# Two-layer token mixer with product-key expert retrieval over 640 tokens

A Trainium2 kernel in Tile, and a series of changes to it. Each change is traced through the code, then its result is given.

The kernel takes 512 tokens of one sequence and 128 tokens of short sequences through two layers, each a mixer followed by an expert network whose 16 experts per head come from top-16 searches in `select`. The short group and the first 128 long tokens fetch their expert rows with indirect DMAs on the Pool queue (`sparse_peer`), while `dense_peer` runs the other 384 tokens through all 128 blocks of experts with TensorE and multiplies by gates that `found` has stored in the DRAM tile `gd`. Python generators interleave these streams, and `gather` advances the indirect fetches by a set number of steps. Tiles of one tag share the slots that `BUFS` grants, and dependency tracking on tiles supplies the semaphores. `after` and `follow` add scheduling-only edges that hold an instruction behind a marked one.

## The inputs

The reference program's inputs, by name, type and shape:

~~~text
x_prompt: float32 [1, 512, 1024]
x_sample: float32 [8, 16, 1024]
cache_conv: float32 [1, 8, 2, 512]
cache_k: float32 [1, 8, 128, 2, 64]
cache_v: float32 [1, 8, 128, 2, 64]
state_hgrn: float32 [1, 8, 8, 128, 128]
norm_mix: float32 [2, 1024]
norm_ffn: float32 [2, 1024]
even_w_in: float32 [1, 1024, 2304]
even_conv_w: float32 [1, 3, 512]
even_q_gain: float32 [1, 64]
even_k_gain: float32 [1, 64]
even_sinks: float32 [1, 8]
even_w_out: float32 [1, 1024, 1024]
hgrn_w_in: float32 [1, 1024, 4096]
hgrn_lb: float32 [2, 1024]
hgrn_out_gain: float32 [1, 1024]
hgrn_w_out: float32 [1, 1024, 1024]
peer_w_query: float32 [2, 1024, 2048]
peer_sub_keys: float32 [2, 8, 2, 128, 128]
peer_u: float32 [2, 16384, 1024]
peer_v: float32 [2, 16384, 1024]
~~~

## The kernel

This version passes the check below. Parts that the changes do not touch are left out, as marked.

~~~python
from contextlib import ExitStack
import concourse.bass as bass
import concourse.tile as tile
from concourse import mybir
from concourse._compat import with_exitstack
from concourse.masks import make_identity
F32 = mybir.dt.float32
F32R = mybir.dt.float32r
I32 = mybir.dt.int32
U32 = mybir.dt.uint32
U16 = mybir.dt.uint16
AF = mybir.ActivationFunctionType
OP = mybir.AluOpType
AX = mybir.AxisListType
EPS = 1e-6
NEG = -1e30
LOW = -3e38
NG = 6
NZ = 3
PACE = ((4,4,4,0)*10+(4,)*90,(3,))
THR = (1, 1, 1)
GM, GR, GS = ((4,),(1,)*40+(2,)*60), (8,8), (8,8)
KT = (1, 0)
LATER = 1000
ORDER = ('SSPSPSPSPSPPPPPPPPSPSPPPSPSPSPSS','SPPP'*50)
K0, SN = 56, (1,)
PS = 1000
SW2 = [('g', 'g', 'g')]
SB2 = ['s']
SW1, S1T = ('u4', 'uh', 'xa'), ('lay', 'lays', 'lay')
SHARE = (3, 3)
FR = (0, 1)
MK = 1
WB = dict(p=['y0','y1'],r=['y2','y3','s','y5'],o=['y4'])
KB = (0, 40)
LD = (1000, 0)
PO = (0, 1)
PEO = (0, 1)
LG = 4
DEEP = (54, 126)
LW = (1000, 1000)
RS = 0
SUM = dict(s=(None, "xn"), t=("vm", "vm"))
KQ = (-1, -1)
FE = ((12, 5, 72), (12, 5, 82))
class Group:
    def __init__(self, name, x, c0, n, tiles):
        self.name, self.x, self.c0, self.n, self.tiles = name, x, c0, n, tiles
    def xk(self, k):
        return self.x[:, k, self.c0:self.c0 + self.n]
@with_exitstack
def kernel_body(ctx: ExitStack, tc: tile.TileContext, t: dict):
    nc = tc.nc
    V, S, P, T, Y = nc.vector, nc.scalar, nc.gpsimd, nc.tensor, nc.sync
    con = ctx.enter_context(tc.tile_pool(name="con", bufs=1))
    sb = ctx.enter_context(tc.tile_pool(name="sb", bufs=1))
    ps = ctx.enter_context(tc.tile_pool(name="ps", bufs=1, space=bass.MemoryType.PSUM))
    dr = ctx.enter_context(tc.tile_pool(name="dr", bufs=1, space=bass.MemoryType.DRAM))
    BUFS = {"u4": 2, "uh": 2, "lo": 2, "v4": 4, "vh": 2, "w3": 2, "ge": 2, "g8": 2,
            "nat": 2, "g": NG, "sq": 2, "at": 2, "ai": 5, "vm": 1, "bt": 2, "bi": 2, "el": 2, "els": 2, "ln": 1,
            "gatea": 2, "mr": 1, "xa": 2, "xb": 4}
    def tl(tag, shape, dt=F32, name=None):
        return sb.tile(shape, dt, name=name or tag, tag=tag, bufs=BUFS.get(tag, 1))
    banks, turn = {}, {}
    def bank(tag):
        return ps.tile([128, 512], F32, name="p" + tag, tag=tag, bufs=1)
    def gps(who):
        turn[who] = turn.get(who, -1) + 1
        return bank(banks[who][turn[who] % len(banks[who])])
    cons = con.tile([128, 78], F32, name="cons")
    Y.dma_start(cons, t["cons"])
    gain = [cons[:, 8 * i:8 * i + 8] for i in range(4)]
    convw = cons[:, 32:44].rearrange("p (j c) -> p j c", c=4)
    og = cons[:, 46:54]
    lbl = cons[:, 54:70].rearrange("p (l c) -> p l c", c=8)
    sinks = cons[:, 70:78]
    xs = con.tile([128, 8, 128], F32, name="xs")
    Y.dma_start(xs, t["xT"][:, :, 512:640])
    xp = con.tile([128, 8, 512], F32, name="xp")
    Y.dma_start(xp, t["xT"][:, :, 0:512])
    GP = Group("p", xp, 0, 512, [(128 * i, "p", i) for i in range(4)])
    GS_ = Group("s", xs, 0, 128, [(0, "s", 0)])
    GT = Group("t", xp, 0, 128, [(0, "p", 0)])
    GA = Group("a", xp, 128, 384, [(128 * i, "p", i + 1) for i in range(3)])
    ident = con.tile([128, 128], F32, name="ident")
    make_identity(nc, ident)
    identr = con.tile([128, 128], F32R, name="identr")
    V.tensor_copy(identr, ident)
    ones = con.tile([128, 128], F32, name="ones")
    V.memset(ones, 1.0)
    ones2 = con.tile([128, 128], F32, name="ones2")
# ... lines 92 to 94 left out
    iota = con.tile([128, 128], F32, name="iota")
    P.iota(iota, pattern=[[1, 128]], base=0, channel_multiplier=0, allow_small_or_imprecise_dtypes=True)
    iota16 = iota[:, 0:16]
    qgain8 = con.tile([128, 1], F32, name="qgain8")
    V.tensor_scalar(qgain8, cons[:, 44:45], 0.125, None, op0=OP.mult)
    kgain = cons[:, 45:46]
    blk = con.tile([128, 128], F32, name="blk")
    P.memset(blk, 1.0)
    bview = blk.rearrange("p (b i) -> p b i", i=16)
    P.affine_select(bview, bview, pattern=[[-16, 8], [0, 16]], compare_op=OP.is_ge, fill=0.0,
                    base=0, channel_multiplier=1)
    P.affine_select(bview, bview, pattern=[[16, 8], [0, 16]], compare_op=OP.is_ge, fill=0.0,
                    base=15, channel_multiplier=-1)
    trib = con.tile([128, 128], F32, name="trib")
    P.affine_select(trib, blk, pattern=[[1, 128]], compare_op=OP.is_ge, fill=0.0,
                    base=0, channel_multiplier=-1)
    pblk = con.tile([128, 8], F32, name="pblk")
    V.tensor_reduce(pblk, bview, axis=AX.X, op=OP.add)
    V.tensor_scalar(pblk, pblk, 1.0 / 16, None, op0=OP.mult)
    par = con.tile([128, 2], F32, name="par")
    V.tensor_reduce(par, pblk.rearrange("p (g e) -> p e g", e=2), axis=AX.X, op=OP.add)
    scanm = con.tile([128, 512], F32, name="scanm")
    V.memset(scanm, 1.0)
    V.memset(scanm[:, 0:512:16], 0.0)
    lbt = con.tile([128, 6, 8], F32, name="lbt")
    V.tensor_tensor(lbt[:, 0], lbl[:, 0], lbl[:, 1], op=OP.max)
    for l in range(2):
        V.tensor_tensor(lbt[:, 1 + l], lbl[:, l], lbt[:, 0], op=OP.subtract)
    S.activation(lbt[:, 1:3], lbt[:, 1:3], AF.Exp)
    V.tensor_tensor(lbt[:, 3], lbt[:, 1], lbt[:, 2], op=OP.add)
    V.reciprocal(lbt[:, 3], lbt[:, 3])
    V.tensor_tensor(lbt[:, 1], lbt[:, 1], lbt[:, 3], op=OP.mult)
    V.tensor_tensor(lbt[:, 2], lbt[:, 2], lbt[:, 3], op=OP.mult)
    V.tensor_tensor(lbt[:, 4], lbt[:, 1], lbt[:, 2], op=OP.add)
    V.tensor_tensor(lbt[:, 4], lbt[:, 4], lbt[:, 1], op=OP.subtract)
    V.tensor_scalar(lbt[:, 5], lbt[:, 4], -1.0, 1.0, op0=OP.mult, op1=OP.add)
    lb, oml = lbt[:, 4], lbt[:, 5]
    zring = []
    for i in range(NZ):
        z = con.tile([128, 2, 63], F32, name=f"zr{i}")
        V.memset(z, 0.0)
        zring.append(z)
    lay = tl("lay", [128, 1536])
    lays = tl("lays", [128, 512])
    kTz = {"p": [lay[:, 512 * g:512 * g + 512] for g in range(2)], "s": [lays[:, 128 * g:128 * g + 128] for g in range(2)]}
    vnat = {"p": lay[:, 1024:1536].rearrange("p (s d) -> p s d", s=4), "s": lays[:, None, 256:384]}
    mask_s = lays[:, 384:512]
    for z in kTz.values():
        V.memset(z[0][64:128], 0.0)
        V.memset(z[1][0:64], 0.0)
    V.tensor_scalar(mask_s, blk, 1.0, -NEG, op0=OP.subtract, op1=OP.mult)
    Y.dma_start(t["o_ks"][:, 0:112, :], t["ck"][:, 16:128, :])
    Y.dma_start(t["o_vs"][:, 0:112, :], t["cv"][:, 16:128, :])
    marks = []
    def follow(ins, m):
        tc.add_manual_dep(ins.ins, m.ins.name, mybir.DependencyInfo(
            mybir.DependencyClass.NoSync, mybir.DependencyReason.SCHED_ONLY), reason="order")
    tg = {"s": dict(w=[('g', 'uh', 'lo')], sq="g", r="g", v="g", a="g", x="g"),
          "p": dict(w=("u4", "uh", "lo"), sq="sq", r="pa", v="pb", a="w3", x="ge")}
    def small(tag, n, name=None):
        return tl(tag, [128, 512 if n > 128 or tag != "idf" else 128], name=name)[:, :n]
    def rsqrt(who, src, n, inv, out):
        vn = small(tg[who]["v"], n, "rs_v")
        a = small(tg[who]["a"], n, "rs_a")
        V.tensor_scalar(vn, src, -0.5 * inv, -0.5 * EPS, op0=OP.mult, op1=OP.add)
        if RS:
            V.reciprocal(a, vn)
# ... lines 162 to 166 left out
        V.tensor_tensor(a, a, vn, op=OP.mult)
        V.scalar_tensor_tensor(out, a, 1.5, out, op0=OP.add, op1=OP.mult)
    def split(hi, lo, src):
        S.activation(hi, src, AF.Copy)
        return V.tensor_tensor(lo, src, hi.bitcast(F32), op=OP.subtract)
    def xhl_tile(G):
        if G is GP:
            w = [tl(tag, [128, 2, 512], F32R, name="xhl") for tag in ("xa", "xa", "xb", "xb", "xb", "xb", "xc", "xd")]
            return lambda v, k: w[k][:, v]
        w = [tl("nat", [128, 8, 128], F32R, name=f"xhl{v}") for v in range(2)]
        return lambda v, k: w[v][:, k]
# ... lines 178 to 193 left out
    def halves(tags, shape, src):
        raw = tl(tags[0], shape, name="wraw")
        Y.dma_start(raw, src)
        hi = tl(tags[1], shape, F32R, name="whi")
        lo = tl(tags[2], shape, F32R, name="wlo")
        d = split(hi, lo, raw)
        if tags[0] == "u4":
            mark[0] = d
        marks.append(d)
        return hi, lo
    def product2(p, w, xhl, first=None):
        for xv, wv in ((0, 0), (1, 0), (0, 1)):
            for k in range(8):
                m = T.matmul(p, w[wv][:, k], xhl(xv, k), start=(k == 0 and xv == wv), stop=(k == 7 and wv == 1))
                if first is not None:
                    follow(m, first)
                    first = None
    def product(p, w, xhl):
        for k in range(8):
            T.matmul(p, w[0][:, k], xhl(0, k), start=(k == 0), stop=False)
            T.matmul(p, w[0][:, k], xhl(1, k), start=False, stop=False)
            T.matmul(p, w[1][:, k], xhl(0, k), start=False, stop=(k == 7))
    def linear(xhl, src):
        w = halves(("u4", "uh", "lo"), [128, 8, 128], src)
        p = gps("p")
        product(p, w, xhl)
        return p
    def linear4(xhl, src, nb=4, keep=None):
# ... lines 222 to 231 left out
        S.activation(rows, p, AF.Copy)
        if keep is not None:
            return rows
        return turned(rows, nb)
    def turned(rows, nb):
        q = gps("s").rearrange("p (b c) -> p b c", b=4)
        for b in range(nb):
            T.transpose(q[:, b], rows[:, 128 * b:128 * b + 128], ident)
        return q
    def split_mix(hl, mix, ks):
        for k in ks:
            split(hl(0, k), hl(1, k), mix(k))
    def out_proj(G, hl, w, r=None):
        if G is GP:
            for d in range(8):
                p = linear(hl, w[d])
                if r is not None:
                    pr = small(tg["p"]["sq"], 512, "pr")
                    V.tensor_tensor(pr, p, r, op=OP.mult)
                    p = pr
                V.tensor_tensor(G.xk(d), G.xk(d), p, op=OP.add)
                yield 1
        else:
            for h in range(2):
                q = linear4(hl, w[4 * h:4 * h + 4])
                if r is not None:
                    pr = small(tg["s"]["x"], 512, "pr").rearrange("p (b c) -> p b c", b=4)
                    V.tensor_tensor(pr, q, r[:, None].to_broadcast([128, 4, 128]), op=OP.mult)
                    q = pr
                xv = G.x[:, 4 * h:4 * h + 4]
                V.tensor_tensor(xv, xv, q, op=OP.add)
                yield 1
    def qk_norm(who, raw, n):
        sq = small(tg[who]["sq"], n, "qsq")
        S.activation(sq, raw, AF.Square)
        q2 = gps(who)[:, :n]
        T.matmul(q2, ones2, sq, start=True, stop=True)
        r = small(tg[who]["r"], n, "qr")
        rsqrt(who, q2, n, 1.0 / 64, r)
        return r
    def put_keys(who, raw, r, n):
        for g in range(2):
            pr = slice(64 * g, 64 * g + 64)
            V.scalar_tensor_tensor(kTz[who][g][pr], raw[pr], kgain[pr], r[pr], op0=OP.mult, op1=OP.mult)
    def conv(o, u, c):
        V.tensor_scalar(o, u[0], convw[:, 0, c:c + 1], None, op0=OP.mult)
        for j in (1, 2):
            V.scalar_tensor_tensor(o, u[j], convw[:, j, c:c + 1], o, op0=OP.mult, op1=OP.add)
    def even_p(mixt):
        w0 = t["w0"]
# ... lines 282 to 488 left out
    def hgrn(G, gs):
# ... lines 490 to 503 left out
        def lins(u):
# ... lines 505 to 519 left out
            yield (kt, kd, qt, vi, el)
        def gate(u):
            p = lin(3, u)
            S.activation(gs[:, u] if isp else gs[:, 4 * u:4 * u + 4].rearrange("p h t -> p (h t)"), p, AF.Silu)
            yield 1
        who = "r" if isp else "s"
        t4 = lambda a: a.rearrange("p (j c) -> p j c", j=4)
        def turn4(out, src):
            p = gps(who)
            for j in range(4):
                T.transpose(p[:, 128 * j:128 * j + 128], src[:, 128 * j:128 * j + 128], ident)
            S.activation(out, p, AF.Copy)
        def masked(vi):
            vm = tl("vm", [128, 4, 2, 128])
            for e in range(2):
                S.activation(vm[:, :, e], t4(vi), AF.Copy, scale=par[:, e:e + 1])
            return vm
        def update(j, cur, nxt, kd, vm, el):
            for r in range(4):
                kv = gps(who)
                rows = slice(32 * r, 32 * r + 32)
                T.matmul(kv[:, 0:256], kd[rows, 128 * j:128 * j + 128], vm[rows, j].rearrange("p e c -> p (e c)"),
                         start=True, stop=True, tile_position=(32 * r, 0))
                for b in range(2 * r, 2 * r + 2):
                    d = V.scalar_tensor_tensor(nxt(b), cur(b), el[:, 8 * j + b:8 * j + b + 1],
                                               kv[:, 128 * (b % 2):128 * (b % 2) + 128], op0=OP.mult, op1=OP.add)
            mark[0] = d if MK else mark[0]
# ... lines 547 to 651 left out
        yield from out_proj(G, hl, t["wo1"], r)
    def best(sv, si, w):
        V.max(out=sv[:, 0:8], in_=w)
        V.max_index(out=si[:, 0:8], in_max=sv[:, 0:8], in_values=w)
        m = tl("mr", [128, 128])[:, :w.shape[-1]]
        V.match_replace(out=m, in_to_replace=sv[:, 0:8], in_values=w, imm_value=LOW)
        V.max(out=sv[:, 8:16], in_=m)
        V.max_index(out=si[:, 8:16], in_max=sv[:, 8:16], in_values=m)
    def route_p(l, xhl, sv, si):
        for hp in range(16):
            if hp % 8 == 0:
# ... lines 663 to 671 left out
            yield 1
    def route_s(l, xhl, sv, si, kt_tag):
        for m in range(4):
            if m % 2 == 0:
# ... lines 676 to 685 left out
            yield 1
    def select(name, sv, si, quad):
        cv = tl("cv", [128, 8, 16])
        ci = tl("ci", [128, 8, 16], U32)
        kf = tl("pb", [128, 2, 8, 16], name="kf")
        s5 = sv.rearrange("p (h s) k -> p h s k", s=2)
        i5 = si.rearrange("p (h s) k -> p h s k", s=2)
        cand = tl(quad, [128, 8, 112], name="cand")
        V.tensor_tensor(cand[:, :, 0:64].rearrange("p h (i j) -> p h i j", i=4),
                        s5[:, :, 0, 0:4, None].to_broadcast([128, 8, 4, 16]),
                        s5[:, :, 1, None, :].to_broadcast([128, 8, 4, 16]), op=OP.add)
        V.tensor_tensor(cand[:, :, 64:112].rearrange("p h (i j) -> p h i j", i=12),
                        s5[:, :, 0, 4:16, None].to_broadcast([128, 8, 12, 4]),
                        s5[:, :, 1, None, 0:4].to_broadcast([128, 8, 12, 4]), op=OP.add)
        for g in range(8):
            best(cv[:, g], ci[:, g], cand[:, g])
        cf = ci.rearrange("p h k -> p (h k)")
        iu = tl("pa", [128, 3, 128], U32, name="iu")
        V.tensor_scalar(iu[:, 0], cf, 4, None, op0=OP.logical_shift_right)
        V.tensor_scalar(iu[:, 1], cf, 2, None, op0=OP.logical_shift_right)
        V.scalar_tensor_tensor(iu[:, 0], iu[:, 1], 12.0, iu[:, 0], op0=OP.subtract, op1=OP.max)
        V.tensor_scalar(iu[:, 1], cf, 3, None, op0=OP.bitwise_and)
        V.tensor_scalar(iu[:, 2], cf, 12, None, op0=OP.bitwise_and)
        V.scalar_tensor_tensor(iu[:, 2], cf, 64.0, iu[:, 2], op0=OP.is_lt, op1=OP.mult)
        V.tensor_tensor(iu[:, 1], iu[:, 1], iu[:, 2], op=OP.add)
        for side in range(2):
            for hh in range(2):
                hs = slice(4 * hh, 4 * hh + 4)
                oh = tl(quad, [128, 64, 16], name="oh")
                V.tensor_tensor(oh, iu[:, side, 64 * hh:64 * hh + 64, None].to_broadcast([128, 64, 16]),
                                iota16[:, None, :].to_broadcast([128, 64, 16]), op=OP.is_equal)
                o4 = oh.rearrange("p (h k) i -> p h k i", h=4)
                V.tensor_tensor(o4, o4, i5[:, hs, side, None, :].to_broadcast([128, 4, 16, 16]), op=OP.mult)
                V.tensor_reduce(kf[:, side, hs].rearrange("p h k -> p (h k)"), oh, axis=AX.X, op=OP.add)
        gate = tl("gate" + name, [128, 8, 16])
        V.tensor_tensor(gate, cv, cv[:, :, 0:1].to_broadcast([128, 8, 16]), op=OP.subtract)
        S.activation(gate, gate, AF.Exp)
        gsum = tl("gsum", [128, 8])
        V.tensor_reduce(gsum, gate, axis=AX.X, op=OP.add)
        V.reciprocal(gsum, gsum)
        V.tensor_tensor(gate, gate, gsum[:, :, None].to_broadcast([128, 8, 16]), op=OP.mult)
        k2 = kf.rearrange("p s h k -> p s (h k)")
        return k2[:, 0], k2[:, 1], gate.rearrange("p h k -> p (h k)")
    def sparse_peer(G, l, xhl, sv, si, quad, acc=None):
        who = G.name
        xn = tl("xn", [128, 1024], name="xnn")
        for hf in range(2):
            p = gps(who)
            for u in range(4):
                for v in range(2):
                    T.matmul(p[:, 128 * u:128 * u + 128], xhl(v, 4 * hf + u), identr, start=(v == 0), stop=(v == 1))
            S.activation(xn[:, 512 * hf:512 * hf + 512], p, AF.Copy)
        k1, k2, gate = select(who, sv, si, quad)
        idf = tl("idf", [128, 128])
        V.scalar_tensor_tensor(idf, k1, 128.0, k2, op0=OP.mult, op1=OP.add)
        idt = None
        if acc is None:
            tp = gps(who)[:, :128]
            T.transpose(tp, idf, ident)
            idt = tl("bt", [128, 128], I32, name="idt")
            V.tensor_copy(idt, tp)
        yield 1
        idx = tl("bi", [128, 128], I32, name="idx")
        after(V.tensor_copy(idx, idf))
        w = tl("wact", [128, 128])
        rows = []
        for s in range(128 + LG):
            if s < 128:
                rows.append(tl("g", [128, 1024], name="gu"))
                P.indirect_dma_start(out=rows[s], out_offset=None, in_=t["u"][l],
                                     in_offset=bass.IndirectOffsetOnAxis(ap=idx[:, s:s + 1], axis=0))
            if s >= LG:
                g = rows[s - LG]
                d = V.tensor_tensor_reduce(out=g, in0=g, in1=xn, scale=1.0, scalar=0.0, op0=OP.mult, op1=OP.add,
                                           accum_out=w[:, s - LG:s - LG + 1])
                if paced[0] == 2:
                    after(d, 4 - s % 4)
                elif s % 4 == 0 and paced[0]:
                    after(d)
            yield 1
        S.activation(w, w, AF.Gelu)
        V.tensor_tensor(w, w, gate, op=OP.mult)
        if acc is not None:
            yield from weighted(G, l, idx, w, acc)
        else:
            yield from multiplied(G, l, idt, w)
    def put(G, l, hf, t0, n, q):
        xv = G.x[:, 4 * hf:4 * hf + 4, G.c0 + t0:G.c0 + t0 + n]
        V.tensor_tensor(xv, xv, q, op=OP.add)
        if l and t0 + n == 128:
            o0 = 512 if G is GS_ else G.c0
            Y.dma_start(t["o_y"][:, 4 * hf:4 * hf + 4, o0:o0 + 128], G.x[:, 4 * hf:4 * hf + 4, G.c0:G.c0 + 128])
    def weighted(G, l, idx, w, acc):
        y = tl(acc, [128, 1024], name="yv")
        rows = []
        for s in range(128 + LG):
            if s < 128:
                rows.append(tl("g", [128, 1024], name="gv"))
                P.indirect_dma_start(out=rows[s], out_offset=None, in_=t["v"][l],
                                     in_offset=bass.IndirectOffsetOnAxis(ap=idx[:, s:s + 1], axis=0))
            if s >= LG:
                e = s - LG
                if e == 0:
                    d = V.tensor_scalar(y, rows[e], w[:, e:e + 1], None, op0=OP.mult)
                else:
                    d = V.scalar_tensor_tensor(y, rows[e], w[:, e:e + 1], y, op0=OP.mult, op1=OP.add)
                if paced[0] == 2:
                    after(d, 4 - s % 4)
                elif s % 4 == 0 and paced[0]:
                    after(d)
            yield 1
        for hf in range(2):
# ... lines 798 to 801 left out
    def multiplied(G, l, idt, w):
# ... lines 803 to 808 left out
        for s in range(128 + LG):
            if s < 128:
                rows.append(tl("g", [128, 1024], name="gv"))
                P.indirect_dma_start(out=rows[s], out_offset=None, in_=t["v"][l],
                                     in_offset=bass.IndirectOffsetOnAxis(ap=idt[:, tok[s]:tok[s] + 1], axis=0))
            yield 1
            if s < LG:
# ... lines 816 to 818 left out
            if c == 0:
# ... lines 820 to 823 left out
                if paced[0] == 2:
                    after(d, 4 - 2 * (j % 2))
                elif j % 2 == 0 and paced[0]:
                    after(d)
            for hf in range(2):
                q0 = 64 * hf + 32 * c
                T.matmul(y[q0:q0 + 32], z[:, c, 31 - j:63 - j], rows[s - LG][:, 512 * hf:512 * hf + 512], start=(j == 0),
                         stop=(j == 31), skip_group_check=True, tile_position=(0, q0))
            if j < 31 or c == 0:
                continue
# ... lines 834 to 840 left out
    def dense_peer(l, xhl, sv, si):
        G = GA
        n = G.n
        FIRST, EACH, NA = FE[l]
        AHEAD = list(range(128 - NA, 128))
        nt = len(G.tiles)
        gd = dr.tile([n // 32, 128, 128, 32], F32, name="gd", tag="gd", bufs=1)
        sd = dr.tile([len(AHEAD), 128, n], F32, name="sd", tag="sd", bufs=1)
        early = iter(AHEAD)
        def ahead(m):
            for _ in range(m):
                k = next(early, None)
                if k is None:
                    return
                w = halves(("u4", "uh", "lo"), [128, 8, 128], t["uT"][l, k])
                i = AHEAD.index(k)
                s = gps("h")[:, :n]
                product(s, w, xhl)
                ge = small("ge", n)
                S.activation(ge, s, AF.Gelu)
                Y.dma_start(sd[i], ge)
        def found(a, k1, k2, gate):
            tr = []
            for v, sc in ((k1, 1.0), (k2, 1.0), (gate, 1.0), (k1, -1.0), (gate, -2.0)):
                if sc > 0:
                    tp = gps("a")[:, :128]
                    T.transpose(tp, v, ident)
                d = tl("ai", [128, 128], name="tr")
                S.activation(d, tp if sc > 0 else tr[0 if v is k1 else 2], AF.Copy, scale=sc)
                tr.append(d)
            k1T, k2T, gT, nk1, ng = tr
            if FR[l]:
                gh = tl("sq", [128, 512], F32R, name="gh")
                split(gh[:, 0:128], ng, gT)
            for q in range(4):
                st = [tl("g8", [128, 64, 32], name=f"st{i}") for i in range(2)]
                for q2 in range(4):
                    t0 = 32 * q + 8 * q2
                    oh = tl("vm" if FR[l] else "vh", [128, 8, 128], name="ohb")
                    V.tensor_tensor(oh, iota[:, None, :].to_broadcast([128, 8, 128]),
                                    k2T[:, t0:t0 + 8, None].to_broadcast([128, 8, 128]), op=OP.is_equal)
                    if FR[l]:
                        e1 = tl("nat", [128, 8, 128], F32R, name="e1")
                        V.tensor_tensor(e1, iota[:, None, :].to_broadcast([128, 8, 128]),
                                        k1T[:, t0:t0 + 8, None].to_broadcast([128, 8, 128]), op=OP.is_equal)
                        ohh = tl("vh", [128, 8, 128], F32R, name="ohh")
                        V.tensor_tensor(ohh, oh, gh[:, t0:t0 + 8, None].bitcast(F32).to_broadcast([128, 8, 128]), op=OP.mult)
                    for t4 in range(2):
                        p = gps("a").rearrange("p (t k) -> p t k", t=4)
                        ats = tl("at", [128, 4, 128], F32R if FR[l] else F32, name="oha")
                        for u in range(4):
                            tt = t0 + 4 * t4 + u
                            at = ats[:, u]
                            if FR[l]:
                                o = 4 * t4 + u
                                S.activation(at, oh[:, o], AF.Copy, scale=ng[:, tt:tt + 1])
                                T.matmul(p[:, u], ohh[:, o], e1[:, o], start=True, stop=False)
                                T.matmul(p[:, u], at, e1[:, o], start=False, stop=True)
                                continue
                            if u % SHARE[l] == SHARE[l] - 1:
                                S.activation(at, iota, AF.Abs, bias=nk1[:, tt:tt + 1])
                                S.activation(at, at, AF.Relu, bias=gT[:, tt:tt + 1], scale=ng[:, tt:tt + 1])
                            else:
                                V.tensor_scalar(at, iota, k1T[:, tt:tt + 1], gT[:, tt:tt + 1],
                                                op0=OP.is_equal, op1=OP.mult)
                            T.matmul(p[:, u], oh[:, 4 * t4 + u], at, start=True, stop=True)
                        o0 = 8 * q2 + 4 * t4
                        for i in range(2):
                            S.activation(st[i][:, :, o0:o0 + 4].rearrange("p k t -> p t k"),
                                         p[:, :, 64 * i:64 * i + 64], AF.Copy)
                for i in range(2):
                    Y.dma_start(gd[4 * a + q, :, 64 * i:64 * i + 64, :], st[i])
                yield 1
        for _ in range(FIRST):
            ahead(1)
            yield 1
        for a in range(nt):
            for _ in found(a, *select("a", sv[:, a], si[:, a], "v4")):
                ahead(EACH)
                yield 1
        ahead(len(AHEAD))
        yp = [[bank(f"y{2 * a + hf}") for hf in range(2)] for a in range(nt)]
        gch = {}
        mult = [None, None]
        def scores(k):
            deep = DEEP[l] > k
            ge = small(("ge", "sq")[k % 2] if deep else "ge", n)
            if k in AHEAD:
                Y.dma_start(ge, sd[AHEAD.index(k)])
            else:
                w = halves(("u4", "uh", "lo"), [128, 8, 128], t["uT"][l, k])
                s = bank("b" if k < KB[l] and k % 2 else "s")[:, :n]
                product2(s, w, xhl, mult[1] if PEO[l] else None) if PO[l] else product(s, w, xhl)
                S.activation(ge, s, AF.Gelu)
            if k % 4 == 0:
                gch[k // 4] = tl("g8", [128, n // 32, 4, 32], name="gch")
                Y.dma_start(gch[k // 4], gd[:, :, k:k + 4, :].rearrange("g p k t -> p g k t"))
            g3 = ge.rearrange("p (g t) -> p g t", t=32)
            marks.append(None)
            marks[-1] = mult[0] = V.tensor_tensor(g3, g3, gch[k // 4][:, :, k % 4], op=OP.mult)
            wt = tl(("w3", "nat")[k % 2] if deep else "w3", [128, 2, 384], F32R, name="wt")[:, :, :n]
            marks.append(split(wt[:, 0], wt[:, 1], ge))
            return wt
        def values(k):
            return halves(("v4", "vh", "lo"), [128, 1024], t["v"][l][128 * k:128 * k + 128])
        def combine(k, wt, vh):
            for wv, vv in ((0, 0), (1, 0), (0, 1)):
                for a in range(nt):
                    for hf in range(2):
                        mult[1] = T.matmul(yp[a][hf], wt[:, wv, 128 * a:128 * a + 128], vh[vv][:, 512 * hf:512 * hf + 512],
                                 start=(k == 0 and wv == 0 and vv == 0), stop=(k == 127 and vv == 1))
        todo = iter(range(128))
        wts, vhs = {}, {}
        for k in range(128):
            while len(wts) <= (2 if DEEP[l] > k + 2 else 1):
                j = next(todo, None)
                if j is None:
                    break
                wts[j] = scores(j)
                if DEEP[l] <= j + 1 and j not in vhs:
                    vhs[j] = values(j)
            for j in (k, k + 1):
                if j < 128 and j not in vhs:
                    vhs[j] = values(j)
            combine(k, wts.pop(k), vhs[k])
            mark[0] = mult[0]
            yield 1
        for a, (c0, kind, i) in enumerate(G.tiles):
            for hf in range(2):
# ... lines 970 to 974 left out
                xv = G.x[:, 4 * hf:4 * hf + 4, G.c0 + c0:G.c0 + c0 + 128]
                V.tensor_tensor(xv, xv, q, op=OP.add)
                if l:
                    Y.dma_start(t["o_y"][:, 4 * hf:4 * hf + 4, G.c0 + c0:G.c0 + c0 + 128], xv)
    mark, paced = [None], [False]
    def after(ins, back=0):
        m = marks[-back] if back and len(marks) >= back else mark[0]
        if m is not None:
            tc.add_manual_dep(ins.ins, m.ins.name, mybir.DependencyInfo(
                mybir.DependencyClass.NoSync, mybir.DependencyReason.SCHED_ONLY), reason="order")
    gathers, late, later = [], [], [LATER]
    def gather(n):
        for _ in range(n):
            at = tc.cur_priority
            tc.cur_priority = at + later[0]
            while gathers:
                try:
                    next(gathers[0])
                    break
                except StopIteration:
                    gathers.pop(0)
            tc.cur_priority = at
    def chain_s(l):
        if l == 0:
# ... lines 999 to 1002 left out
        tags = S1T if l else ("g", "g", "g")
        top = tl(tags[1], [128, 384], name="tops")
        sv = top[:, 0:256].rearrange("p (h k) -> p h k", k=16)
        si = top[:, 256:384].bitcast(U16).rearrange("p (h k) -> p h k", k=16)
        yield from route_s(l, xhl, sv, si, tags[0])
        sp = sparse_peer(GS_, l, xhl, sv, si, tags[2], SUM["s"][l])
        next(sp)
        gathers.append(sp)
        yield 1
    def mixer_p(l):
        if l == 0:
            mixt = [tl("v4", [128, 2, 512], name=f"mix{i}") for i in range(4)]
            yield from even_p(mixt)
        else:
            yield from hgrn(GP, GsP([tl("v4", [128, 2, 512], name=f"gs{i}") for i in range(4)]))
    class GsP:
        def __init__(self, w):
            self.w = w
        def __getitem__(self, key):
            return self.w[key[1] // 2][:, key[1] % 2]
    banks.update({"s": ["b", "y5"], "p": ["y0", "y1", "y2", "y3", "y4", "s"], "v": ["b"], "t": ["y4"]})
    cs = chain_s(0)
    for l in range(2):
        if l:
            tg["p"].update(sq="w3", r="ge", v="ge", a="g8")
            banks.update(WB)
        order = iter(ORDER[l])
        mp = mixer_p(l)
        mk, mark[0], paced[0] = 0, None, THR[0]
        later[0] = LW[l]
        while True:
            w = next(order, "P")
            if w == "S":
                if cs is not None:
                    next(cs, None)
                continue
            if next(mp, None) is None:
                break
            if gathers:
                gather(GM[l][mk % len(GM[l])])
                mk += 1
                if l and mk == PS:
                    banks["p"] = ["y0", "y1", "s"]
        for _ in cs or ():
            pass
        paced[0] = False
        later[0] = LATER
        xhl = rmsnorm(GP, 1 + 2 * l)
        banks.update({"p": ["y0", "y1", "y2", "y3"], "a": ["y0", "y1", "y2", "y3"], "h": ["s", "y5"]})
        sv, si = tl("v4", [128, 4, 16, 16], name="sv"), tl("w3", [128, 4, 16, 16], U16, name="si")
        xa = lambda v, k, xhl=xhl: xhl(v, k)[:, 128:512]
        xt = lambda v, k, xhl=xhl: xhl(v, k)[:, 0:128]
        de = dense_peer(l, xa, sv[:, 1:4], si[:, 1:4])
        for i, _ in enumerate(route_p(l, xhl, sv, si)):
            if i < FE[l][0]:
                next(de)
            gather(GR[l])
        spt = sparse_peer(GT, l, xt, sv[:, 0], si[:, 0], "v4", SUM["t"][l])
        next(spt)
        if KT[l] < 0:
            gathers.append(spt)
        for i in range(12):
            next(de)
            if i == KQ[l]:
                gathers.append(spt)
            gather(GS[l])
        mark[0], paced[0] = None, THR[1 + l]
        marks.clear()
        later[0] = LD[l]
        if l == 0:
            banks.update({"s": ["s"], "u": ['b']})
            tg["s"] = dict(w=[SW1], sq="sq", r="pa", v="pb", a="idf", x="pa")
            cs = chain_s(1)
        for k, _ in enumerate(de):
            if k == KT[l]:
                gathers.append(spt)
            if l or gathers and (gathers[0] is spt or cs is not None):
                gather(PACE[l][k % len(PACE[l])])
            if l == 0 and cs is not None and k >= K0:
                if spt not in gathers:
                    tg["s"]["w"] = SW2
                    banks["s"] = SB2
                    if late and next(late[0], None) is None:
                        late.pop(0)
                for _ in range(SN[k % len(SN)]):
                    if cs is not None and next(cs, None) is None:
                        cs = None
        if l == 0:
            while late:
                for _ in late.pop(0):
                    pass
            for _ in cs or ():
                pass
            cs = None
        paced[0] = False
        later[0] = LATER
        while gathers and (l or gathers[0] is spt):
            gather(1)
def kernel(**inputs):
    import numpy as np
# ... lines 1103 to 1105 left out
    C = np.ascontiguousarray
    def blocks(w):
        return C(w.reshape(8, 128, -1, 128).transpose(2, 1, 0, 3))
    def col(v):
        return v.reshape(8, 128).T
# ... lines 1111 to 1117 left out
    cons = np.concatenate(
        [col(a["norm_mix"][0]), col(a["norm_ffn"][0]), col(a["norm_mix"][1]), col(a["norm_ffn"][1]),
         a["even_conv_w"][0].reshape(3, 4, 128).transpose(2, 0, 1).reshape(128, 12),
         np.tile(a["even_q_gain"][0], 2)[:, None], np.tile(a["even_k_gain"][0], 2)[:, None],
         col(a["hgrn_out_gain"][0]),
         a["hgrn_lb"].reshape(2, 8, 128).transpose(2, 0, 1).reshape(128, 16),
         np.broadcast_to(a["even_sinks"][0], (128, 8))], 1)
    ins = {
        "xT": C(xall.T.reshape(8, 128, 640).transpose(1, 0, 2)),
        "cons": C(cons),
# ... lines 1128 to 1138 left out
    }
    ins["uT"] = C(np.stack([blocks(u.T) for u in a["peer_u"]]))
    for l in range(2):
        ins[f"u{l}"] = C(a["peer_u"][l])
        ins[f"v{l}"] = C(a["peer_v"][l])
    outs = {
        "o_y": (128, 8, 640), "o_cp": (128, 4, 2), "o_kp": (128, 128), "o_vp": (128, 128), "o_sp": (128, 8, 128),
# ... lines 1146 to 1149 left out
    for k, v in ins.items():
        t[k] = nc.dram_tensor(k, v.shape, mybir.dt.from_np(v.dtype), kind="ExternalInput").ap()
    for k, s in outs.items():
        t[k] = nc.dram_tensor(k, s, F32, kind="ExternalOutput").ap()
    t["u"] = [t["u0"], t["u1"]]
    t["v"] = [t["v0"], t["v1"]]
    with tile.TileContext(nc, schedule_with_timeline_sim=True) as tc:
        kernel_body(tc, t)
    r = run_bass_kernel_spmd(nc, [ins], core_ids=[0]).results[0]
    y = r["o_y"].transpose(1, 0, 2).reshape(1024, 640).T
    return (
# ... lines 1161 to 1172 left out
~~~

## The check

Each version is built for the chip and then run in the instruction-level simulator with its race detector on. The run must end, and the outputs must be finite and agree with the reference within bounds. A version can fail by a data race (a PSUM bank conflict among them), a semaphore race, a deadlock, NaN or inf, wrong values, a read of memory that it has not written, or a refusal by the build. The simulator fills memory that was never written with NaN and refuses most reads of bytes that still belong to an earlier tile. Tile gives a tile its slot at its first write; tiles of one tag take their slots in the order in which the code first writes them, while other ready work may be reordered; a deadlock over slots is found when the kernel is built.

## Change 1, to the kernel above

~~~diff
--- before.py
+++ after.py
@@ -42,7 +42,8 @@
 RS = 0
 SUM = dict(s=(None, "xn"), t=("vm", "vm"))
 KQ = (-1, -1)
-FE = ((12, 5, 72), (12, 5, 82))
+SC = (0, 1)
+FE = ((12, 5, 72), (12, 8, 82))
 class Group:
     def __init__(self, name, x, c0, n, tiles):
         self.name, self.x, self.c0, self.n, self.tiles = name, x, c0, n, tiles
@@ -129,6 +130,27 @@
     V.tensor_tensor(lbt[:, 4], lbt[:, 4], lbt[:, 1], op=OP.subtract)
     V.tensor_scalar(lbt[:, 5], lbt[:, 4], -1.0, 1.0, op0=OP.mult, op1=OP.add)
     lb, oml = lbt[:, 4], lbt[:, 5]
+    place = con.tile([128, 2], F32, name="place")
+    P.iota(place[:, 0:1], pattern=[[1, 1]], base=0, channel_multiplier=1, allow_small_or_imprecise_dtypes=True)
+    for g in range(3):
+        V.tensor_scalar(place[:, 1:2], place[:, 0:1], g * (32.0 * 128 * 128) + 32.0 * (g + 1), 32.0 * 128 * 128 - 32,
+                        op0=OP.is_ge, op1=OP.mult)
+        V.tensor_tensor(place[:, 0:1], place[:, 0:1], place[:, 1:2], op=OP.add)
+    gz = dr.tile([4, 128, 128, 32], F32, name="gz", tag="gz", bufs=1)
+    zero = con.tile([128, 256], F32, name="zero")
+    V.memset(zero, 0.0)
+    stone = con.tile([1, 1], F32, name="stone")
+    fills = []
+    def cleared():
+        flat = gz.rearrange("g p k t -> (g p k t)").rearrange("(p r c) -> p r c", p=128, c=256)
+        for i in range(0, 64, 16):
+            fills.append(Y.dma_start(flat[:, i:i + 16], zero[:, None].to_broadcast([128, 16, 256])))
+            for _ in range(6):
+                yield 1
+    def behind(ins, others):
+        for d in others:
+            tc.add_manual_dep(ins.ins, d.ins.name, mybir.DependencyInfo(
+                mybir.DependencyClass.Sync, mybir.DependencyReason.DATA), reason="gates in DRAM")
     zring = []
     for i in range(NZ):
         z = con.tile([128, 2, 63], F32, name=f"zr{i}")
@@ -911,10 +933,35 @@
                 for i in range(2):
                     Y.dma_start(gd[4 * a + q, :, 64 * i:64 * i + 64, :], st[i])
                 yield 1
+        def spread(k1, k2, gate):
+            at = tl("ai", [128, 128], name="at0")
+            V.scalar_tensor_tensor(at, k2, 128.0, k1, op0=OP.mult, op1=OP.add)
+            V.tensor_scalar(at, at, 32.0, place[:, 0:1], op0=OP.mult, op1=OP.add)
+            ati = tl("ai", [128, 128], I32, name="ati")
+            V.tensor_copy(ati, at)
+            flat = gz.rearrange("g p k (t o) -> (g p k t) o", o=1)
+            last = fills
+            for h in range(9):
+                f = P.memset(stone, 0.0)
+                behind(f, last)
+                if fences:
+                    follow(f, fences[-1])
+                fences.append(f)
+                last = []
+                for j in range(16 * h, min(16 * h + 16, 128)):
+                    d = P.indirect_dma_start(out=flat, out_offset=bass.IndirectOffsetOnAxis(ap=ati[:, j:j + 1], axis=0),
+                                             in_=gate[:, j:j + 1], in_offset=None, compute_op=OP.add)
+                    tc.declare_no_dep(d.ins, group="gz", reason="other elements")
+                    tc.add_to_no_dep_group("gz", d.ins)
+                    follow(d, f)
+                    last.append(d)
+        fences = []
         for _ in range(FIRST):
             ahead(1)
             yield 1
-        for a in range(nt):
+        if SC[l]:
+            spread(*select("a", sv[:, 0], si[:, 0], "v4"))
+        for a in range(SC[l], nt):
             for _ in found(a, *select("a", sv[:, a], si[:, a], "v4")):
                 ahead(EACH)
                 yield 1
@@ -934,7 +981,10 @@
                 S.activation(ge, s, AF.Gelu)
             if k % 4 == 0:
                 gch[k // 4] = tl("g8", [128, n // 32, 4, 32], name="gch")
-                Y.dma_start(gch[k // 4], gd[:, :, k:k + 4, :].rearrange("g p k t -> p g k t"))
+                if SC[l]:
+                    behind(Y.dma_start(gch[k // 4][:, 0:4], gz[:, :, k:k + 4, :].rearrange("g p k t -> p g k t")), fences[-1:])
+                g0 = 4 * SC[l]
+                Y.dma_start(gch[k // 4][:, g0:], gd[g0:, :, k:k + 4, :].rearrange("g p k t -> p g k t"))
             g3 = ge.rearrange("p (g t) -> p g t", t=32)
             marks.append(None)
             marks[-1] = mult[0] = V.tensor_tensor(g3, g3, gch[k // 4][:, :, k % 4], op=OP.mult)
@@ -1027,11 +1077,13 @@
             tg["p"].update(sq="w3", r="ge", v="ge", a="g8")
             banks.update(WB)
         order = iter(ORDER[l])
+        clears = cleared() if SC[l] else iter(())
         mp = mixer_p(l)
         mk, mark[0], paced[0] = 0, None, THR[0]
         later[0] = LW[l]
         while True:
             w = next(order, "P")
+            next(clears, None)
             if w == "S":
                 if cs is not None:
                     next(cs, None)
@@ -1043,6 +1095,8 @@
                 mk += 1
                 if l and mk == PS:
                     banks["p"] = ["y0", "y1", "s"]
+        for _ in clears:
+            pass
         for _ in cs or ():
             pass
         paced[0] = False
@@ -1061,7 +1115,7 @@
         next(spt)
         if KT[l] < 0:
             gathers.append(spt)
-        for i in range(12):
+        for i in range(12 - 4 * SC[l]):
             next(de)
             if i == KQ[l]:
                 gathers.append(spt)
~~~

The change builds layer 1's gates for the first dense tile by accumulating indirect scatters into a zero-filled DRAM buffer gz, at offsets from place, instead of through found. Two things are to be checked: whether the three threshold passes leave place holding each partition's block and token offset in gz, and whether the fences on stone order fills, scatters and reads of gz.

`place[:, 0:1]` starts as the partition p, and a pass that fires adds B - 32, with B = 32 * 128 * 128 = 524,288. Pass 0 tests 32 and moves tokens 32 to 127 to B + (p - 32). Pass 1 tests B + 64, which only p >= 96 meets, giving 2B + (p - 64). Pass 2 tests 2B + 96, above the greatest value, 2B + 63. Tokens 64 to 95 stay at B + 32 to B + 63.

With A = 128 * k2 + k1 the offset is 32A plus `place`. Token p + 32 at A and token p (32 to 63) at A + 1 therefore share an element of `gz`. Fences separate heads, but neighbouring scatters among a head's 16 have no wait between them, and `tc.declare_no_dep(d.ins, group="gz", reason="other elements")` drops tracking.

There are 32 token pairs, 256 column pairs and 8 heads: 65,536 chances over 16,384 numbers. When two neighbouring columns meet, the later accumulate reads what the earlier still writes; the Trainium skill's DMA page orders nothing across engines. Misplaced gates also spoil values, but the scatters race before outputs are compared.

Verdict: it fails with a data race.

Result: the version failed with a data race.

~~~text
RaceCondition: Single-core race (core 0)
READ(gz_123) without proper synchronization with prior op WRITE(gz_123) that updates DMASW2_49 to 1568, but this READ only waited on DMASW2_49 >= 1552. Both are SDMA packets (numbered per (queue, engine) ring, over the whole run, in the order their producers registered them): prior is packet #778 on SWDGE queue 0 (qPoolDynamic) engine 7; current is packet #779 on SWDGE queue 0 (qPoolDynamic) engine 15: different SDMA engines of one queue, and nothing but a waited semaphore orders packets across engines. Remedy: wait the earlier DMA's semaphore before issuing the later one, or keep every packet [cut]
[cut]
~~~

## Change 2, to the kernel above

~~~diff
--- before.py
+++ after.py
@@ -42,7 +42,8 @@
 RS = 0
 SUM = dict(s=(None, "xn"), t=("vm", "vm"))
 KQ = (-1, -1)
-FE = ((12, 5, 72), (12, 5, 82))
+SC = (0, 1)
+FE = ((12, 5, 72), (12, 8, 82))
 class Group:
     def __init__(self, name, x, c0, n, tiles):
         self.name, self.x, self.c0, self.n, self.tiles = name, x, c0, n, tiles
@@ -129,6 +130,29 @@
     V.tensor_tensor(lbt[:, 4], lbt[:, 4], lbt[:, 1], op=OP.subtract)
     V.tensor_scalar(lbt[:, 5], lbt[:, 4], -1.0, 1.0, op0=OP.mult, op1=OP.add)
     lb, oml = lbt[:, 4], lbt[:, 5]
+    place = con.tile([128, 2], F32, name="place")
+    P.iota(place[:, 0:1], pattern=[[1, 1]], base=0, channel_multiplier=1, allow_small_or_imprecise_dtypes=True)
+    for g in range(3):
+        V.tensor_scalar(place[:, 1:2], place[:, 0:1], g * (32.0 * 128 * 128) + 32, 32.0 * 128 * 128 - 32,
+                        op0=OP.is_ge, op1=OP.mult)
+        V.tensor_tensor(place[:, 0:1], place[:, 0:1], place[:, 1:2], op=OP.add)
+    gz = dr.tile([4, 128, 128, 32], F32, name="gz", tag="gz", bufs=1)
+    zero = con.tile([128, 256], F32, name="zero")
+    stone = con.tile([1, 1], F32, name="stone")
+    fills = []
+    def cleared():
+        while mark[0] is None:
+            yield 1
+        after(V.memset(zero, 0.0))
+        flat = gz.rearrange("g p k t -> (g p k t)").rearrange("(p r c) -> p r c", p=128, c=256)
+        for i in range(0, 64, 16):
+            fills.append(Y.dma_start(flat[:, i:i + 16], zero[:, None].to_broadcast([128, 16, 256])))
+            for _ in range(6):
+                yield 1
+    def behind(ins, others):
+        for d in others:
+            tc.add_manual_dep(ins.ins, d.ins.name, mybir.DependencyInfo(
+                mybir.DependencyClass.Sync, mybir.DependencyReason.DATA), reason="gates in DRAM")
     zring = []
     for i in range(NZ):
         z = con.tile([128, 2, 63], F32, name=f"zr{i}")
@@ -911,10 +935,35 @@
                 for i in range(2):
                     Y.dma_start(gd[4 * a + q, :, 64 * i:64 * i + 64, :], st[i])
                 yield 1
+        def spread(k1, k2, gate):
+            at = tl("ai", [128, 128], name="at0")
+            V.scalar_tensor_tensor(at, k2, 128.0, k1, op0=OP.mult, op1=OP.add)
+            V.tensor_scalar(at, at, 32.0, place[:, 0:1], op0=OP.mult, op1=OP.add)
+            ati = tl("ai", [128, 128], I32, name="ati")
+            V.tensor_copy(ati, at)
+            flat = gz.rearrange("g p k (t o) -> (g p k t) o", o=1)
+            last = fills
+            for h in range(9):
+                f = P.memset(stone, 0.0)
+                behind(f, last)
+                if fences:
+                    follow(f, fences[-1])
+                fences.append(f)
+                last = []
+                for j in range(16 * h, min(16 * h + 16, 128)):
+                    d = P.indirect_dma_start(out=flat, out_offset=bass.IndirectOffsetOnAxis(ap=ati[:, j:j + 1], axis=0),
+                                             in_=gate[:, j:j + 1], in_offset=None, compute_op=OP.add)
+                    tc.declare_no_dep(d.ins, group="gz", reason="other elements")
+                    tc.add_to_no_dep_group("gz", d.ins)
+                    follow(d, f)
+                    last.append(d)
+        fences = []
         for _ in range(FIRST):
             ahead(1)
             yield 1
-        for a in range(nt):
+        if SC[l]:
+            spread(*select("a", sv[:, 0], si[:, 0], "v4"))
+        for a in range(SC[l], nt):
             for _ in found(a, *select("a", sv[:, a], si[:, a], "v4")):
                 ahead(EACH)
                 yield 1
@@ -934,7 +983,10 @@
                 S.activation(ge, s, AF.Gelu)
             if k % 4 == 0:
                 gch[k // 4] = tl("g8", [128, n // 32, 4, 32], name="gch")
-                Y.dma_start(gch[k // 4], gd[:, :, k:k + 4, :].rearrange("g p k t -> p g k t"))
+                if SC[l]:
+                    behind(Y.dma_start(gch[k // 4][:, 0:4], gz[:, :, k:k + 4, :].rearrange("g p k t -> p g k t")), fences[-1:])
+                g0 = 4 * SC[l]
+                Y.dma_start(gch[k // 4][:, g0:], gd[g0:, :, k:k + 4, :].rearrange("g p k t -> p g k t"))
             g3 = ge.rearrange("p (g t) -> p g t", t=32)
             marks.append(None)
             marks[-1] = mult[0] = V.tensor_tensor(g3, g3, gch[k // 4][:, :, k % 4], op=OP.mult)
@@ -1027,11 +1079,13 @@
             tg["p"].update(sq="w3", r="ge", v="ge", a="g8")
             banks.update(WB)
         order = iter(ORDER[l])
+        clears = cleared() if SC[l] else iter(())
         mp = mixer_p(l)
         mk, mark[0], paced[0] = 0, None, THR[0]
         later[0] = LW[l]
         while True:
             w = next(order, "P")
+            next(clears, None)
             if w == "S":
                 if cs is not None:
                     next(cs, None)
@@ -1043,6 +1097,8 @@
                 mk += 1
                 if l and mk == PS:
                     banks["p"] = ["y0", "y1", "s"]
+        for _ in clears:
+            pass
         for _ in cs or ():
             pass
         paced[0] = False
@@ -1061,7 +1117,7 @@
         next(spt)
         if KT[l] < 0:
             gathers.append(spt)
-        for i in range(12):
+        for i in range(12 - 4 * SC[l]):
             next(de)
             if i == KQ[l]:
                 gathers.append(spt)
~~~

The change replaces found for layer 1's first dense tile by accumulating scatters into a zeroed DRAM buffer gz, with at0 and ati under tag ai. Two things are to be checked: whether the memset fences on stone keep fills, scatters to repeated elements and reads of gz in order, and whether the ai and gatea slots held for the scatters are released for later tiles.

Four fills of 16 rows cover 64 rows of 256 in 128 partitions, all 2,097,152 elements of `gz`, and the first `P.memset(stone, 0.0)` is synced behind them. `place` is (p // 32) * 524,288 + p % 32, so tokens never share an element, and a head's 16 columns are distinct candidate pairs. Each later memset is synced behind the previous 16 scatters, and the next 16 `follow` it on the Pool queue, strict FIFO by the Trainium skill's PSUM page. The ninth closes head 7, and every `gz` load is `behind` it through `fences[-1:]`. Fills, repeats and reads are ordered.

Tag ai has 5 slots: `at0`, `ati` and the first three `tr` tiles of a = 1. The fourth takes the slot that `V.tensor_copy(ati, at)` frees, and the fifth that slot again, since layer 1 never reads the fourth, or that of `ati` after 128 scatters. Tag gatea has 2, and a = 1's gate is freed by its transpose. The scatters need the fills, `ati`, `gate` and the memsets; zero's memset stands behind an earlier mixer instruction. None needs a later tile or spt's `idf`, so the slots come free.

Verdict: it passes the check.

Result: the version passed the check.

## Change 3, on top of change 2

~~~diff
--- before.py
+++ after.py
@@ -43,7 +43,7 @@
 SUM = dict(s=(None, "xn"), t=("vm", "vm"))
 KQ = (-1, -1)
 SC = (0, 1)
-FE = ((12, 5, 72), (12, 8, 82))
+FE = ((12, 5, 72), (12, 10, 94))
 class Group:
     def __init__(self, name, x, c0, n, tiles):
         self.name, self.x, self.c0, self.n, self.tiles = name, x, c0, n, tiles
@@ -59,7 +59,7 @@
     dr = ctx.enter_context(tc.tile_pool(name="dr", bufs=1, space=bass.MemoryType.DRAM))
     BUFS = {"u4": 2, "uh": 2, "lo": 2, "v4": 4, "vh": 2, "w3": 2, "ge": 2, "g8": 2,
             "nat": 2, "g": NG, "sq": 2, "at": 2, "ai": 5, "vm": 1, "bt": 2, "bi": 2, "el": 2, "els": 2, "ln": 1,
-            "gatea": 2, "mr": 1, "xa": 2, "xb": 4}
+            "gatea": 3, "mr": 1, "xa": 2, "xb": 4}
     def tl(tag, shape, dt=F32, name=None):
         return sb.tile(shape, dt, name=name or tag, tag=tag, bufs=BUFS.get(tag, 1))
     banks, turn = {}, {}
@@ -137,16 +137,16 @@
                         op0=OP.is_ge, op1=OP.mult)
         V.tensor_tensor(place[:, 0:1], place[:, 0:1], place[:, 1:2], op=OP.add)
     gz = dr.tile([4, 128, 128, 32], F32, name="gz", tag="gz", bufs=1)
-    zero = con.tile([128, 256], F32, name="zero")
+    zero = con.tile([128, 128], F32, name="zero")
     stone = con.tile([1, 1], F32, name="stone")
     fills = []
     def cleared():
         while mark[0] is None:
             yield 1
         after(V.memset(zero, 0.0))
-        flat = gz.rearrange("g p k t -> (g p k t)").rearrange("(p r c) -> p r c", p=128, c=256)
-        for i in range(0, 64, 16):
-            fills.append(Y.dma_start(flat[:, i:i + 16], zero[:, None].to_broadcast([128, 16, 256])))
+        flat = gz.rearrange("g p k t -> (g p k t)").rearrange("(p r c) -> p r c", p=128, c=128)
+        for i in range(0, 128, 32):
+            fills.append(Y.dma_start(flat[:, i:i + 32], zero[:, None].to_broadcast([128, 32, 128])))
             for _ in range(6):
                 yield 1
     def behind(ins, others):
@@ -936,10 +936,10 @@
                     Y.dma_start(gd[4 * a + q, :, 64 * i:64 * i + 64, :], st[i])
                 yield 1
         def spread(k1, k2, gate):
-            at = tl("ai", [128, 128], name="at0")
+            at = tl("idf", [128, 128], name="at0")
             V.scalar_tensor_tensor(at, k2, 128.0, k1, op0=OP.mult, op1=OP.add)
             V.tensor_scalar(at, at, 32.0, place[:, 0:1], op0=OP.mult, op1=OP.add)
-            ati = tl("ai", [128, 128], I32, name="ati")
+            ati = tl("bt", [128, 128], I32, name="ati")
             V.tensor_copy(ati, at)
             flat = gz.rearrange("g p k (t o) -> (g p k t) o", o=1)
             last = fills
@@ -961,9 +961,7 @@
         for _ in range(FIRST):
             ahead(1)
             yield 1
-        if SC[l]:
-            spread(*select("a", sv[:, 0], si[:, 0], "v4"))
-        for a in range(SC[l], nt):
+        for a in range(nt):
             for _ in found(a, *select("a", sv[:, a], si[:, a], "v4")):
                 ahead(EACH)
                 yield 1
@@ -983,10 +981,7 @@
                 S.activation(ge, s, AF.Gelu)
             if k % 4 == 0:
                 gch[k // 4] = tl("g8", [128, n // 32, 4, 32], name="gch")
-                if SC[l]:
-                    behind(Y.dma_start(gch[k // 4][:, 0:4], gz[:, :, k:k + 4, :].rearrange("g p k t -> p g k t")), fences[-1:])
-                g0 = 4 * SC[l]
-                Y.dma_start(gch[k // 4][:, g0:], gd[g0:, :, k:k + 4, :].rearrange("g p k t -> p g k t"))
+                Y.dma_start(gch[k // 4], gd[:, :, k:k + 4, :].rearrange("g p k t -> p g k t"))
             g3 = ge.rearrange("p (g t) -> p g t", t=32)
             marks.append(None)
             marks[-1] = mult[0] = V.tensor_tensor(g3, g3, gch[k // 4][:, :, k % 4], op=OP.mult)
@@ -1113,11 +1108,14 @@
             if i < FE[l][0]:
                 next(de)
             gather(GR[l])
+        if SC[l]:
+            next(de)
+            gather(GS[l])
         spt = sparse_peer(GT, l, xt, sv[:, 0], si[:, 0], "v4", SUM["t"][l])
         next(spt)
         if KT[l] < 0:
             gathers.append(spt)
-        for i in range(12 - 4 * SC[l]):
+        for i in range(12 - 5 * SC[l]):
             next(de)
             if i == KQ[l]:
                 gathers.append(spt)
~~~

The change returns layer 1's first tile to found, leaves spread uncalled, retags and resizes some buffers, and takes one dense_peer step before spt, leaving four steps for the final loop. Two things are to be checked: whether every gd block is written before scores reads it, and whether spt and the remaining select and found steps obtain their shared slots without a circular wait.

`gd` has 384 // 32 = 12 blocks. `found` stores block 4a + q in two halves, for a = 0 to 2 and q = 0 to 3: 24 stores, all issued before `yp` and so before any `scores`. `gd` is outside the group that `spread` would declare, so tracking holds each load of `gd[:, :, k:k + 4, :]` behind them. Every block read is written.

`de` has 24 steps before its main loop: 12 in `route_p`, 1 before `spt`, 7 after, and a = 2's four at k = 0 to 3. The step before `spt` includes the transposes that read select's `kf`, so pb is released for spt's `kf`, which its `idf` line reads before the yield. spt then holds xn, gatet and idf, tags that no later `select` or `found` requests.

`spt` joins `gathers` at k = 0. If the short group's fetches are done, its `idf` copy stands behind `mark[0]`, a split inside `ahead`: 12 + 8 * 10 = 92 of 94 were done, and this step does the last two. That split, like the multiplies of `scores` that are marked later, uses no spt tile. `weighted` requests vm only after 132 steps at 3 per iteration, when `found` has finished with it. No wait closes a circle.

Verdict: it passes the check.

Result: the version passed the check.
